# A change to a kernel

A Trainium2 kernel in Tile. Each change is traced through the code before it is run; then its result is given, and at the end why.

## The inputs

From the reference program:

~~~python
D_MODEL = 2048
BATCH = 1
SEQ = 256
DEPTH = 1
N_BRANCH = 4
BRANCH_W = 512
ML_HEADS = 4
ML_DQK = 64
ML_DV = 128
ML_CHUNK = 128
ML_CONV = 3
ATT_WINDOW = (128, 512, 2048)
ATT_DIL = (1, 4, 16)
ATT_NGROUP = 3
ATT_HEADS = 8
ATT_DH = 64
ATT_W = ATT_NGROUP * ATT_HEADS * ATT_DH
SG_CHUNK = 128
SG_GROUPS = 4
SG_DG = BRANCH_W // SG_GROUPS
POOL_WINDOWS = (2, 4, 8, 16)
POOL_DG = BRANCH_W // len(POOL_WINDOWS)
N_EGROUPS = 4
EXP_PER_GROUP = 8
N_EXPERTS = N_EGROUPS * EXP_PER_GROUP
TOP_K = 2
D_EXPERT = 512
MOE_BLOCK = 128
ALPHA = (2.0 * DEPTH) ** 0.25
BETA = (8.0 * DEPTH) ** -0.25
LN_EPS = 1e-5
NEG = -1e30
IN_SIZES = (ML_HEADS * ML_DQK, ML_HEADS * ML_DQK, ML_HEADS * ML_DV, ML_HEADS * ML_DV, 2 * 2 * ML_HEADS,
            ATT_W, ATT_W, ATT_W, BRANCH_W, BRANCH_W, BRANCH_W)
D_IN = sum(IN_SIZES)
IN_SPLITS = tuple(int(c) for c in np.cumsum(IN_SIZES)[:-1])
kernel_name = "hybrid_bidir_mlstm_dilattn_sgmlp_pool_hmoe"
_first_inputs = setup_inputs
~~~

The reference program's inputs, by name, type and shape:

~~~text
x: float32 [1, 256, 2048]
w_in: float32 [1, 2048, 7696]
ml_conv_w: float32 [1, 3, 512]
ml_gate_b: float32 [1, 2, 2, 4]
ml_norm_w: float32 [1, 512]
sg_ln_g: float32 [1, 512]
sg_ln_b: float32 [1, 512]
sg_w: float32 [1, 4, 128, 128]
sg_b: float32 [1, 4, 128]
pool_w: float32 [1, 4, 128, 128]
pool_scale: float32 [1, 512]
w_gate: float32 [1, 2048, 8192]
b_gate: float32 [1, 8192]
w_branch: float32 [1, 4, 512, 2048]
w_out: float32 [1, 2048, 2048]
ln1_g: float32 [1, 2048]
ln1_b: float32 [1, 2048]
w_router_group: float32 [1, 2048, 4]
b_router_group: float32 [1, 4]
w_router_expert: float32 [1, 2048, 32]
b_router_expert: float32 [1, 32]
w_exp_gate: float32 [1, 32, 2048, 512]
w_exp_up: float32 [1, 32, 2048, 512]
w_exp_down: float32 [1, 32, 512, 2048]
ln2_g: float32 [1, 2048]
ln2_b: float32 [1, 2048]
~~~

## The kernel

This version passes the check below. Parts that the changes do not touch are left out, as marked.

~~~python
from contextlib import ExitStack
from itertools import count
import concourse.bass as bass
import concourse.tile as tile
from concourse import mybir
from concourse.bass import ds
from concourse.masks import make_identity
from concourse._compat import with_exitstack
F32 = mybir.dt.float32
F32R = mybir.dt.float32r
I32 = mybir.dt.int32
BF = mybir.dt.bfloat16
AF = mybir.ActivationFunctionType
OP = mybir.AluOpType
AX = mybir.AxisListType.X
PSUM = bass.MemoryType.PSUM
P = 128
T = 256
D = 2048
KT = D // P
NB = 4
NE = 32
CAP = 64
DE = 512
ALPHA = 2.0 ** 0.25
EPS = 1e-5
NEG = -1e30
MQ, MV, MO, AQ, AK, AV, SU, SV, PP = 0, 512, 1024, 1552, 3088, 4624, 6160, 6672, 7184
KC = 2
RAWN, SPLN = 6, 3
IN_ORDER = [MQ, MV, MO, SU, SV, PP] + [c + 512 * g for c in (AV, AK, AQ) for g in range(3)]
MIXERS = 0, 2, 3, 1
RINGS, LATE, RESIDUAL = (5, 8, 3, 1, 1), 8, 3
TURN = (0, 5), (1, 8), (2, 3), (3, 1), (4, 1)
LAST = (0, 512), (512, 512), (1024, 512), (1536, 256), (1792, 256)
EARLY = 25, 40, 3
AHEAD = (0, 6, 12), (0, 6, 12), (0, 8), ()
START = 40
@with_exitstack
def kernel_body(ctx: ExitStack, tc: tile.TileContext, a, out):
    nc = tc.nc
    V, S, G, PE = nc.vector, nc.scalar, nc.gpsimd, nc.tensor
    def pool(name, bufs=1, **kw):
        return ctx.enter_context(tc.tile_pool(name=name, bufs=bufs, **kw))
    loads_in_order = ExitStack()
    loads_in_order.enter_context(tc.manual_schedule(engines={mybir.EngineType.SP}))
    glob = pool("glob")
# ... lines 48 to 50 left out
    splp = dense.enter_context(tc.tile_pool(name="splp", bufs=SPLN))
    rawp = dense.enter_context(tc.tile_pool(name="rawp", bufs=RAWN))
    bigm = dense.enter_context(tc.tile_pool(name="bigm", bufs=1))
    big = bigx.enter_context(tc.tile_pool(name="big", bufs=1))
    pacc = pool("pacc", 2, space=PSUM)
    psm = pool("psm", 4, space=PSUM)
    def big_tile(tag, dt, name):
        return big.tile([P, 4096], dt, tag=tag, name=name)
    def mid_tile(tag, dt, name):
        return bigm.tile([P, 12 * T if tag[-1] == "a" else 4 * T + 8], dt, tag=tag, name=name)
    def sm(name):
        return psm.tile([P, 512], F32, tag="sm", name=name)
    def acc2(name):
        return pacc.tile([P, 1024], F32, tag="acc", name=name)
    bg = []
    def tick():
        while bg:
            try:
                next(bg[0])
                return
            except StopIteration:
                bg.pop(0)
    def drain():
        while bg:
            tick()
    zeros = splp.tile([P, P], mybir.dt.bfloat16, tag="lo", name="zeros")
# ... lines 77 to 81 left out
    xl = big_tile("b2", F32R, "xl").rearrange("p (k t) -> p k t", k=KT)
    def split(hi, lo, src):
        S.activation(hi, src, AF.Copy)
        V.tensor_tensor(lo, src, hi.bitcast(F32), op=OP.subtract)
    def load_x(k0, n):
        r = rawp.tile([P, n, T], F32, tag="raw", name="xraw")
        nc.sync.dma_start(r, a["xT"].rearrange("(p k) t -> p k t", p=P)[:, k0:k0 + n])
        split(xh[:, k0:k0 + n], xl[:, k0:k0 + n], r)
    def load_split(view, k0, c0, xload=False):
        w = 512
        r = rawp.tile([P, KC, w], F32, tag="raw", name="wraw")
        h = splp.tile([P, KC, w], F32R, tag="hi", name="whi")
        l = splp.tile([P, KC, w], F32R, tag="lo", name="wlo")
# ... lines 95 to 100 left out
        if xload and k0 == KT - 2 * KC:
            started.append(G.tensor_copy(glob.tile([1, 1], F32, name="mark"), r[0:1, 0, 0:1]).ins)
# ... lines 103 to 121 left out
    def side_load(dst, src):
        with tc.issue_after(started[0]):
            nc.gpsimd.dma_start(dst, src)
    def next_block():
        while len(ready) < SPLN - 1:
            spec = next(blocks, None)
            if spec is None:
                break
            ready.append(load_split(*spec))
        return ready.pop(0)
    def dense_T(nk, rh, rl):
        ps = acc2("ps_t")
        for k0 in range(0, nk, KC):
# ... lines 135 to 144 left out
        return ps
    def dense_N(nk, rh, rl, between=None, halves=False):
        ps = [acc2("ps_n")]
        if halves:
# ... lines 149 to 174 left out
    ident = glob.tile([P, P], F32, name="ident")
    epsc = glob.tile([P, 1], F32, name="epsc")
    cols = glob.tile([P, 116], F32, name="cols")
# ... lines 178 to 181 left out
    wr = glob.tile([P, KT, 36], F32, tag="wr", name="wr")
    wrs = glob.tile([P, 2, 36], F32, name="wrs")
    g1k = glob.tile([P, KT], F32, name="g1k")
    b1k = glob.tile([P, KT], F32, name="b1k")
    rbias = glob.tile([1, 36], F32, name="rbias")
    def constants():
# ... lines 188 to 190 left out
        rows = rawp.tile([116, P], F32, tag="raw", name="rows")
# ... lines 192 to 201 left out
    def router_constants():
# ... lines 203 to 210 left out
        ones = rawp.tile([P, P], F32, tag="raw", name="ones")
        G.memset(ones, 1.0)
        wtmp = rawp.tile([P, KT, 36], F32, tag="raw", name="wtmp")
# ... lines 214 to 226 left out
    vap = pool_x.enter_context(tc.tile_pool(name="vap", bufs=1, side="right"))
    va = vap.tile([P, 3, 2, 512], F32, name="va")
    mixx = ExitStack()
    mix = mixx.enter_context(tc.tile_pool(name="mix", bufs=1, side="right"))
# ... lines 231 to 238 left out
    def conv_silu():
        for m in range(4):
            V.tensor_scalar(qk[:, m], qkp[:, m, 0:256], convw[:, m:m + 1], None, op0=OP.mult)
            for j in (1, 2):
                V.scalar_tensor_tensor(qk[:, m], qkp[:, m, j:j + 256], convw[:, 4 * j + m:4 * j + m + 1], qk[:, m],
                                       op0=OP.mult, op1=OP.add)
            yield
        S.activation(m5[:, 1032:2056], m5[:, 1032:2056], AF.Silu)
        V.tensor_scalar(m5[:, 1032:1544], m5[:, 1032:1544], 0.125, None, op0=OP.mult)
    NR = 64
    rt_ = lambda n: mix.tile([NR, T], F32, tag=n, name=n)
    gs = mix.tile([16, T], F32, name="gs")
    wgr = mix.tile([P, KT, 16], F32, name="wgr")
    wgs = mix.tile([P, KT, 48], F32R, name="wgs")
# ... lines 253 to 259 left out
        pg = sm("ps_gates")
# ... lines 261 to 267 left out
    acol = mix.tile([P, 2, NR], F32, name="acol")
    fcol = mix.tile([P, 2, NR], F32, name="fcol")
    def mlstm():
        zi, zf = rt_("zi"), rt_("zf")
        gb = mix.tile([NR, 2], F32, name="gb")
# ... lines 273 to 284 left out
        S.activation(e, e, AF.Exp, scale=-1.0)
        V.tensor_scalar(w, e, 1.0, None, op0=OP.add)
        yield
        S.activation(y, w, AF.Ln)
        V.tensor_scalar(w, w, 1.0, None, op0=OP.subtract)
        V.tensor_scalar(den, w, 0.0, None, op0=OP.is_equal)
        V.tensor_tensor(w, w, den, op=OP.add)
        yield
        V.tensor_tensor(y, y, den, op=OP.add)
        V.reciprocal(w, w)
        V.tensor_tensor(y, y, w, op=OP.mult)
        V.tensor_tensor(y, y, e, op=OP.mult)
        yield
        lf = den
        V.scalar_tensor_tensor(lf, zf, 0.0, y, op0=OP.min, op1=OP.subtract)
# ... lines 300 to 304 left out
        on = rt_("e")
        G.memset(on, 1.0)
        bc = rt_("w")
        V.tensor_tensor_scan(bc, on, fl2, 0.0, op0=OP.mult, op1=OP.add)
        aa = zi2
        V.tensor_tensor(aa, zi2, bc, op=OP.subtract)
        yield
        mm = rt_("y")
        V.tensor_tensor_scan(mm, aa, aa, 0.0, op0=OP.max, op1=OP.max)
        flr = rt_("fl2")
        V.tensor_tensor(flr, bc, mm, op=OP.add)
        S.activation(flr, flr, AF.Exp, scale=-1.0)
# ... lines 317 to 322 left out
        nm2 = mix.tile([P, T], F32R, name="nm2")
        twohot = mix.tile([P, NR], F32R, name="twohot")
# ... lines 325 to 333 left out
        stat = mix.tile([P, 8, 6], F32, name="stat")
        mv = mix.tile([P, 8, 2], F32, name="mv")
        sT, pT = {}, {}
        def weights(h, d):
            if d == 0:
# ... lines 339 to 343 left out
                sT[h] = mix.tile([P, 2, T], F32, tag="sT", name="sT", bufs=2)
# ... lines 345 to 348 left out
            for s in range(2):
                lo, hi = (s * P, T) if d == 0 else (0, (s + 1) * P)
                e1 = mix.tile([P, T], F32, tag="e1", name="e1", bufs=4)
# ... lines 352 to 359 left out
        def values(h, d):
# ... lines 361 to 368 left out
            for t in range(2):
                o = psn[:, t * 129:(t + 1) * 129]
                dn = mix.tile([P, 1], F32, tag="dn", name="dn", bufs=4)
# ... lines 372 to 389 left out
        rstd = mix.tile([P, 8], F32, name="rstd")
# ... lines 391 to 397 left out
        for h in range(4):
# ... lines 399 to 402 left out
            yt = mix.tile([P, T], F32, tag="yt", name="yt", bufs=2)
            V.scalar_tensor_tensor(yt, pt[:, :T], mlnw[:, h:h + 1], so[:, h], op0=OP.mult, op1=OP.mult)
            split(yh[:, 0, h], yl[:, 0, h], yt)
    sgw = mix.tile([P, 4, P], F32, name="sgw")
    sgr = {n: mix.tile([P, 512], F32, name=n) for n in ("sg_ln_g", "sg_ln_b", "sg_b")}
    def sg_constants():
        side_load(sgw, a["sg_wT"])
        for n, dst in sgr.items():
            r = rawp.tile([1, 512], F32, tag="raw", name="sgrow")
            side_load(r, a[n].rearrange("(o c) -> o c", o=1))
            G.partition_broadcast(dst, r)
            yield
    def spatial_gating():
        sstat = mix.tile([P, 2, 6], F32, name="sstat")
        smv = mix.tile([P, 2, 2], F32, name="smv")
        srs = mix.tile([P, 2], F32, name="srs")
# ... lines 419 to 429 left out
        for g in range(4):
# ... lines 431 to 433 left out
            yt = mix.tile([P, T], F32, tag="yt", name="yt", bufs=2)
# ... lines 435 to 439 left out
    pw = mix.tile([P, 4, P], F32, name="pw")
    pp = mix.tile([P, 4, 272], F32, name="pp")
    def pooling():
        ti = mix.tile([P, T], F32, name="ti")
        with tc.issue_after(started[0]):
            G.iota(ti, pattern=[[1, T]], base=0, channel_multiplier=0, allow_small_or_imprecise_dtypes=True)
        for g in range(4):
            h = 1 << g
            cnt = mix.tile([P, T], F32, tag="cnt", name="cnt")
            ct = mix.tile([P, T], F32, tag="ct", name="ct")
# ... lines 450 to 455 left out
            while w < 2 * h:
                n -= w
                nx = mix.tile([P, 272], F32, tag="win", name="win", bufs=2)
# ... lines 459 to 461 left out
            dd = mix.tile([P, T], F32, tag="ct", name="dd")
# ... lines 463 to 467 left out
            yt = mix.tile([P, T], F32, tag="yt", name="yt", bufs=2)
# ... lines 469 to 497 left out
    def v_rows(g, vT):
        for s in range(2):
            pt = sm("pt_v")
            for m in range(4):
                PE.transpose(pt[:, m * P:(m + 1) * P], vT[:, m, s * P:(s + 1) * P], ident)
            S.activation(va[:, g, s], pt, AF.Copy)
            yield
    for g in range(3):
        ps = dense_T(KT, xh, xl)
        vT = rawp.tile([P, 4, T], F32, tag="raw", name="vT")
# ... lines 508 to 513 left out
    att = attx.enter_context(tc.tile_pool(name="att", bufs=1, side="right", reuse_waits="tile"))
    jrow = att.tile([P, T], F32, name="jrow")
    nd = att.tile([P, 2, 512], F32, name="nd")
    icol = att.tile([P, 2], F32, name="icol")
    def distances():
# ... lines 519 to 527 left out
        for s in range(2):
            dist = att.tile([P, T], F32, tag="yta", name="dist", bufs=2)
# ... lines 530 to 534 left out
            dint = att.tile([P, P], I32, tag="dint", name="dint", bufs=2)
            V.tensor_copy(dint, dist[:, s * P:(s + 1) * P])
            for g, msk in ((1, 3), (2, 15)):
                o = nd[:, s, T + P * (g - 1):T + P * g]
                dm = att.tile([P, P], I32, tag="dint", name="dm", bufs=2)
                V.tensor_scalar(dm, dint, msk, None, op0=OP.bitwise_and)
                dmf = att.tile([P, P], F32, tag="sc", name="dmf", bufs=2)
# ... lines 542 to 548 left out
    qa, ka = (bigm.tile([P, 12, T], F32, tag=tag, name=nm) for tag, nm in (("m5a", "qa"), ("m6a", "ka")))
    q2 = [bigm.tile([P, 3, T], F32R, tag=tag, name="q2") for tag in ("m5b", "m6b")]
    k2 = att.tile([P, 2, 3, 2, T], F32R, name="k2")
# ... lines 552 to 561 left out
    def attention():
        sc, pT = {}, {}
        def parts(hp):
            S.activation(q2[0], qa[:, hp:12:4], AF.Copy)
            G.tensor_tensor(q2[1], qa[:, hp:12:4], q2[0].bitcast(F32), op=OP.subtract)
            for j in range(2):
                pr = slice(64 * j, 64 * j + 64)
                S.activation(k2[pr, 0, :, j], ka[pr, hp:12:4], AF.Copy)
                G.tensor_tensor(k2[pr, 1, :, j], ka[pr, hp:12:4], k2[pr, 0, :, j].bitcast(F32), op=OP.subtract)
        def scores(hp, s):
# ... lines 572 to 581 left out
            for j in range(2):
                slope = 2.0 ** (-(2 * hp + j + 1) / 3.0)
                t = att.tile([P, 512], F32, tag="sc", name="sc", bufs=2)
# ... lines 585 to 588 left out
                st = att.tile([P, 4], F32, tag="st", name="st", bufs=4)
# ... lines 590 to 594 left out
        def turn(hp, s, j):
            if s == 0:
                pT[hp, j] = att.tile([P, 2, 512], F32, tag="pT", name="pT", bufs=3)
            ptp = sm("pt_p")
            for b in range(4):
                PE.transpose(ptp[:, b * P:(b + 1) * P], sc[hp, s, j][:, b * P:(b + 1) * P], ident)
            S.activation(pT[hp, j][:, s], ptp, AF.Copy)
        def outputs(hp):
# ... lines 603 to 613 left out
            yt = att.tile([P, T], F32, tag="yta", name="yta", bufs=2)
# ... lines 615 to 632 left out
    rings, x1p, xk_p, ys_p, xe_p, hs_p, ex_p = [], [], [], [], [], [], []
    w1v = a["w_exp_gate"].rearrange("e (p k) f -> e p (k f)", p=P)
    w3v = a["w_exp_up"].rearrange("e (p k) f -> e p (k f)", p=P)
    w2v = a["w_exp_down"].rearrange("e (p k) c -> e p k c", p=P)
# ... lines 637 to 650 left out
    loads = list(expert_loads())
    loaded = {}
    used = [0]
    def places():
        turn = [i for i in TURN for i in [i[0]] * i[1]]
        slot = lambda i: rings[i].tile([P, 2048], F32, tag="er", name="er")
        for i in turn:
            yield slot(i)
        yield ys_p[0].tile([P, 2048], F32, tag="ys", name="er_ys")
        for s in range(2):
            yield x1p[0].tile([P, D], F32, tag=f"x1{s}", name="er_x1")
        while True:
            for i in turn:
                yield slot(i)
    place = places()
    issued = count()
    def prefetch():
        i, t = next(issued), next(place)
        src = loads[i]
        nc.sync.dma_start(t if len(src.shape) == 2 else t[:, :src.shape[1] * src.shape[2]].rearrange("p (k c) -> p k c", k=src.shape[1]), src)
        loaded[i] = t
    def eload():
        while used[0] not in loaded:
            prefetch()
        used[0] += 1
        return loaded.pop(used[0] - 1)
    def early():
        for i in range(EARLY[1]):
            if i >= EARLY[0] and (i - EARLY[0]) % EARLY[2] == 0:
                prefetch()
            yield
    def quarters(t):
        return [t[:, q * 4 * T:(q + 1) * 4 * T].rearrange("p (k t) -> p k t", k=4) for q in range(t.shape[1] // (4 * T))]
    bg.append(attention())
    gat = att
    for db in range(4):
        mer = gat.tile([P, 4 * T], F32, tag="mer", name="mer")
        for i, n in enumerate(MIXERS):
            ps = dense_T(KT, xh, xl)
            sig = gat.tile([P, 4 * T], F32, tag="sig", name="sig")
# ... lines 691 to 705 left out
        if db == 0:
            attx.close()
            pool_x.close()
            rings.append(pool("ring_e", RINGS[0], side="right", reuse_waits="tile"))
            gatx = ExitStack()
            gat = gatx.enter_context(tc.tile_pool(name="gat", bufs=1, side="right", reuse_waits="tile"))
# ... lines 712 to 715 left out
    bigx.close()
    x1p.append(pool("x1p", side="right", reuse_waits="tile"))
    rings.append(pool("ring_a", RINGS[1], side="right", reuse_waits="tile"))
    x1 = [x1p[0].tile([P, D], F32, tag=f"x1{s}", name="x1") for s in range(2)]
    def bcast_row(dst, src, row):
        nc.gpsimd.dma_start(row, src.rearrange("(o c) -> o c", o=1))
        G.partition_broadcast(dst, row)
    stat = glob.tile([P, 2, 5, 6], F32, name="lstat")
    def ln_stats(s):
        mv = glob.tile([P, 2], F32, tag="lmv", name="lmv", bufs=2)
        rs = glob.tile([P, 2], F32, tag="lrs", name="lrs", bufs=2)
        V.bn_aggr(mv, stat[:, s, 0:4])
        S.activation(rs[:, 0:1], mv[:, 1:2], AF.Sqrt, bias=epsc)
        V.reciprocal(rs[:, 0:1], rs[:, 0:1])
        V.scalar_tensor_tensor(rs[:, 1:2], mv[:, 0:1], -1.0, rs[:, 0:1], op0=OP.mult, op1=OP.mult)
        return mv, rs
    wrp = ExitStack()
    wrt = wrp.enter_context(tc.tile_pool(name="wrt", bufs=1))
    wr2 = wrt.tile([P, 12, 72], F32R, name="wr2")
    split(wr2[:, :, 0:36], wr2[:, :, 36:72], wr[:, 0:12])
    stack = glob.tile([72, 36], F32, name="stack")
    V.tensor_tensor(stack, ident[0:72, 0:36], ident[0:72, 36:72], op=OP.add)
    pl, pl2 = sm("ps_lg"), sm("ps_lg2")
    last = [None]
    def router_products(c):
        yield
        for j in range(0, 4, 2):
# ... lines 743 to 747 left out
            xt = rawp.tile([P, 2, 2, T], F32R, tag="raw", name="x1T")
# ... lines 749 to 755 left out
        if c == 2:
            S.activation(glob.tile([P, 1], F32, tag="warm", name="warm"), stat[:, 0, 2, 1:2], AF.Sqrt, bias=epsc, scale=0.0)
            lgt = rawp.tile([72, T], F32, tag="raw", name="lgt")
# ... lines 759 to 763 left out
    def last_router_products(s):
        pt = sm("pt_x1")
        for i in range(4):
            PE.transpose(pt[:, i * P:(i + 1) * P], x1[s][:, (12 + i) * P:(13 + i) * P], ident)
        xt = splp.tile([P, 512], F32, tag="lo", name="x1T")
        S.activation(xt, pt, AF.Copy)
        for i in range(4):
            last[0] = PE.matmul(pl[:, 36 * s:36 * s + 36], xt[:, i * P:(i + 1) * P], wr[:, 12 + i],
                                start=False, stop=(i == 3), skip_group_check=True)
    for c in range(4):
        cc = slice(512 * c, 512 * (c + 1))
# ... lines 775 to 787 left out
    dense.close()
    xe_p.append(pool("xep", reuse_waits="tile"))
    ys_p.append(pool("ysp", reuse_waits="tile"))
    rings.append(pool("ring_b", RINGS[2], reuse_waits="tile"))
    xk_p.append(pool("xkp", reuse_waits="tile"))
    hs_p.append(pool("hsp", reuse_waits="tile"))
    for i, n in enumerate(RINGS[3:]):
        rings.append(pool(f"ring_c{i}", n, reuse_waits="tile"))
    rt = pool("rt", 1, reuse_waits="tile")
    ex_p.append(pool("ex", 1, reuse_waits="tile"))
    iv = rt.tile([P, NE], F32, name="iv")
    i64 = rt.tile([P, CAP], F32, name="i64")
    onesb = rt.tile([P, P], BF, name="onesb")
    upper = rt.tile([P, P], BF, name="upper")
# ... lines 802 to 805 left out
    lg = rt.tile([P, 2, 36], F32, name="lg")
    for s in range(2):
        V.scalar_tensor_tensor(lg[:, s], pl[:, s * 36:(s + 1) * 36], rss[s][:, 0:1], wrs[:, 1], op0=OP.mult, op1=OP.add)
    xk = xk_p[0].tile([P, 2, KT, P], F32, name="xk")
# ... lines 810 to 813 left out
    r1 = lambda n: rt.tile([P, 2, 1], F32, name=n)
    def first_max(src, n, nm):
        mx, ix = r1("mx" + nm), r1("ix" + nm)
        eq = rt.tile([P, 2, n], F32, name="eq" + nm)
        V.tensor_reduce(mx, src, axis=AX, op=OP.max)
        for s in range(2):
            V.scalar_tensor_tensor(eq[:, s], src[:, s], mx[:, s], iv[:, :n], op0=OP.is_equal, op1=OP.mult)
        V.tensor_reduce(ix, eq, axis=AX, op=OP.min)
        return mx, ix
    wrf = wr.rearrange("p k c -> p (k c)")
# ... lines 824 to 826 left out
    products_in_order = ExitStack()
    products_in_order.enter_context(tc.manual_schedule(engines={mybir.EngineType.PE}))
    def keep_clock(t, n=1):
        n_ = t.shape[1] * t.shape[2]
        for i in range(n):
            PE.matmul(junk[0:n_], t.rearrange("p s e -> p (s e)"), wrf[:, 0:512], start=True, stop=True)
    keep_clock(lg, 2)
    gmx, gix = first_max(lg[:, :, 0:4], 4, "g")
    gneg = rt.tile([P, 2, 4], F32, name="gneg")
    for s in range(2):
        V.tensor_scalar(gneg[:, s], iv[:, :4], gix[:, s], NEG, op0=OP.not_equal, op1=OP.mult)
    le = rt.tile([P, 2, NE], F32, name="le")
# ... lines 839 to 842 left out
    oh1 = rt.tile([P, 2, NE], F32, name="oh1")
    V.tensor_tensor(oh1, iv[:, None, :].to_broadcast([P, 2, NE]), ix1.to_broadcast([P, 2, NE]), op=OP.is_equal)
    keep_clock(oh1)
    le2 = rt.tile([P, 2, NE], F32, name="le2")
# ... lines 847 to 849 left out
    asg = rt.tile([P, 2, NE], BF, name="asg")
# ... lines 851 to 856 left out
    pos = rt.tile([P, 2, NE], F32, name="pos")
    V.scalar_tensor_tensor(pos.rearrange("p s e -> p (s e)"), pp_[:, 0:64], 1.0, asg.rearrange("p s e -> p (s e)"),
                           op0=OP.add, op1=OP.mult)
    wts = rt.tile([P, 2, NE], F32, name="wts")
    cnt = rt.tile([1, NE + 1], I32, name="cnt")
    def route_weights():
        pe4 = rt.tile([P, 2, 4], F32, name="pe4")
# ... lines 864 to 866 left out
        V.tensor_reduce(psel, pe4, axis=AX, op=OP.add)
        V.reciprocal(psel, psel)
        ex, w1s, w2s = r1("ex"), r1("w1s"), r1("w2s")
        V.tensor_tensor(ex, mx2, mx1, op=OP.subtract)
        S.activation(ex, ex, AF.Exp)
        V.tensor_scalar(w1s, ex, 1.0, None, op0=OP.add)
        V.reciprocal(w1s, w1s)
        V.tensor_tensor(w2s, ex, w1s, op=OP.mult)
        V.tensor_tensor(w1s, w1s, psel, op=OP.mult)
        V.tensor_tensor(w2s, w2s, psel, op=OP.mult)
# ... lines 877 to 880 left out
        for s in range(2):
            PE.matmul(pc[:, 0:NE], onesb, asg[:, s], start=(s == 0), stop=(s == 1))
        V.tensor_copy(cnt[:, 0:NE], pc[0:1, 0:NE])
        V.tensor_reduce(cnt[:, NE:NE + 1], pc[0:1, 0:NE], axis=AX, op=OP.max)
    rows2, quarter = [], ex_p[0].tile([24, 4], F32, name="quarter")
    def load_rows():
        r = next(place)
        rows, hi = r[0:24, 0:512], r[0:24, 512:1024]
        for i in range(6):
            nc.gpsimd.dma_start(rows.rearrange("(c i) x -> i c x", i=6)[i],
                                a["ln2_b" if i % 2 else "ln2_g"].rearrange("(m c) -> m c", c=512))
        for j, k in enumerate(("ln1_g", "ln1_b")):
            nc.gpsimd.dma_start(r[24 + 4 * j:28 + 4 * j, 0:512], a[k].rearrange("(m c) -> m c", c=512))
        six = ident[0:24, 0:24].rearrange("p (c i) -> p c i", i=6)
        V.tensor_reduce(quarter, six, axis=AX, op=OP.add)
        sel = ex_p[0].tile([24, 1], F32, name="sel")
        V.tensor_reduce(sel, six[:, :, 2:4], axis=mybir.AxisListType.XY, op=OP.add)
        V.tensor_scalar(sel, sel, -1.0, None, op0=OP.mult)
        S.activation(hi.bitcast(F32R), rows, AF.Copy)
        rows2.append(glob.tile([24, 512], F32R, tag="wr", name="rows2"))
        V.scalar_tensor_tensor(rows2[0], hi, sel, rows, op0=OP.mult, op1=OP.add)
        return r[0:32, 0:512]
    def row(rows, i):
        pg = sm("ps_ln")
        n = rows.shape[0]
        PE.matmul(pg, ident[:n, i:i + 1].to_broadcast([n, P]), rows, start=True, stop=True)
        return pg
    g2 = []
    def ln2_scale():
        pgs = []
        for c in range(4):
            pgs.append(row(g2[0][0:4, 0:512], c))
            yield
        for c in range(4):
            S.activation(g2[0][:, 512 * c:512 * (c + 1)], pgs[c], AF.Copy)
        yield
    def residual(rows):
        for c in range(4):
            cc = slice(512 * c, 512 * (c + 1))
            pg = row(rows, 24 + c)
            for s in range(2):
                pr = sm("ps_r")
                V.scalar_tensor_tensor(pr.rearrange("p (q k) -> p q k", k=KT),
                                       xk[:, s, :, 32 * c:32 * (c + 1)].rearrange("p k q -> p q k"), ALPHA,
                                       pg.rearrange("p (q k) -> p q k", k=KT), op0=OP.mult, op1=OP.mult)
                V.tensor_tensor(acc[s][:, cc], acc[s][:, cc], pr, op=OP.add)
            yield
            pg = row(rows, 28 + c)
            for s in range(2):
                V.scalar_tensor_tensor(acc[s][:, cc], pg, ALPHA, acc[s][:, cc], op0=OP.mult, op1=OP.add)
            yield
    def affine(i, o, src, k):
        if i % 2:
            return S.activation(o, src, AF.Identity, bias=b1k[:, k:k + 1], scale=g1k[:, k:k + 1])
        return V.tensor_scalar(o, src, g1k[:, k:k + 1], b1k[:, k:k + 1], op0=OP.mult, op1=OP.add)
    def late_block(e, b):
        pcol = ex_p[0].tile([P, 2, 2], F32, tag="pcol", name="pcol")
        V.tensor_scalar(pcol[:, 0, :, None], pos[:, :, ds(e, 1)], float(b * CAP), None, op0=OP.subtract)
        V.tensor_copy(pcol[:, 1, :, None], wts[:, :, ds(e, 1)])
        hst = hs_p[0].tile([P, 2, DE], F32, tag="hs", name="hs_l")
        oh, ow = (hst[:, 1, o:o + 2 * CAP].rearrange("p (s c) -> p s c", s=2) for o in (4 * CAP, 6 * CAP))
        for s in range(2):
            V.tensor_scalar(oh[:, s], i64, pcol[:, 0, s:s + 1], None, op0=OP.is_equal)
            V.tensor_scalar(ow[:, s], oh[:, s], pcol[:, 1, s:s + 1], None, op0=OP.mult)
        xe = rings[2].tile([P, KT, CAP], F32, tag="er", name="xe_l")
        for k in range(0, KT, 8):
            pd = sm("ps_dl")
            for j in range(8):
                for s in range(2):
                    PE.matmul(pd[:, j * CAP:(j + 1) * CAP], xk[:, s, k + j], oh[:, s], start=(s == 0), stop=(s == 1))
            for j in range(8):
                affine(k // 8, xe[:, k + j], pd[:, j * CAP:(j + 1) * CAP], k + j)
        gu = acc2("gu_l")
        for wv, o0 in ((w1v, 0), (w3v, 512)):
            for k0 in range(0, KT, 2):
                wt = rings[2].tile([P, 1024], F32, tag="er", name="er_l")
                nc.scalar.dma_start(wt, wv[ds(e, 1), :, k0 * DE:(k0 + 2) * DE].rearrange("e p f -> (e p) f"))
                for k in range(2):
                    PE.matmul(gu[:CAP, o0:o0 + 512], xe[:, k0 + k], wt[:, k * DE:(k + 1) * DE],
                              start=(k0 + k == 0), stop=(k0 + k == KT - 1))
        hs = hst[:, 0]
        S.activation(hs[:CAP], gu[:CAP, 0:512], AF.Silu)
        V.tensor_tensor(hs[:CAP], hs[:CAP], gu[:CAP, 512:1024], op=OP.mult)
        hsk = hs[:CAP].rearrange("p (f k) -> p k f", k=4)
        pt = sm("pt_l")
        for k in range(4):
            PE.transpose(pt[:, k * CAP:(k + 1) * CAP], hsk[:, k], ident[:CAP, :CAP])
        hT = hst[:, 1, :4 * CAP].rearrange("p (k c) -> p k c", k=4)
        V.tensor_copy(hT.rearrange("p k c -> p (k c)"), pt[:, :4 * CAP])
        pt = sm("pt_l2")
        for s in range(2):
            PE.transpose(pt[:CAP, s * P:(s + 1) * P], ow[:, s], ident)
        cb = ex_p[0].tile([P, 2 * P], F32, tag="cb", name="cb_l")
        V.tensor_copy(cb[:CAP], pt[:CAP, :2 * P])
        for hf in range(2):
            py = acc2("py_l")
            for k in range(4):
                wt = rings[2].tile([P, 1024], F32, tag="er", name="er_l")
                nc.scalar.dma_start(wt, w2v[ds(e, 1), :, k, hf * 1024:(hf + 1) * 1024].rearrange("e p c -> (e p) c"))
                for c in range(2):
                    PE.matmul(py[:CAP, c * 512:(c + 1) * 512], hT[:, k], wt[:, c * 512:(c + 1) * 512],
                              start=(k == 0), stop=(k == 3))
            ys = rings[2].tile([P, 1024], F32, tag="er", name="ys_l")
            V.tensor_copy(ys[:CAP], py[:CAP])
            for s in range(2):
                for c in range(2):
                    pc = sm("ps_cl")
                    PE.matmul(pc, cb[:CAP, s * P:(s + 1) * P], ys[:CAP, c * 512:(c + 1) * 512], start=True, stop=True)
                    o = acc[s][:, hf * 1024 + c * 512:hf * 1024 + (c + 1) * 512]
                    V.tensor_tensor(o, o, pc, op=OP.add)
    def dispatch(p):
        oh = ex_p[0].tile([P, 2, 2, CAP], F32, tag="oh", name="oh", bufs=2)
        eg = slice(2 * p, 2 * p + 2)
        V.tensor_tensor(oh, i64[:, None, None, :].to_broadcast([P, 2, 2, CAP]),
                        pos[:, :, eg, None].to_broadcast([P, 2, 2, CAP]), op=OP.is_equal)
        xe = xe_p[0].tile([P, KT, 2, CAP], F32, tag="xe", name="xe")
        return xe, oh
    lastxe = [None, None]
    def dispatch_part(p, k):
        xe, oh = keep[p]
        pd = sm("ps_d")
        for j in range(4):
            for s in range(2):
                PE.matmul(pd[:, j * P:(j + 1) * P], xk[:, s, k + j], oh[:, s].rearrange("p e c -> p (e c)"),
                          start=(s == 0), stop=(s == 1))
        for j in range(4):
            lastxe[k // 4 % 2] = affine(k // 4, xe[:, k + j].rearrange("p e c -> p (e c)"), pd[:, j * P:(j + 1) * P], k + j)
    def gate_up(p, beside):
        gu = acc2("gu")
        for i, o0 in enumerate((0, 512)):
            for k0 in range(0, KT, 2):
                for f in beside.get(8 * i + k0 // 2, ()):
                    f()
                xe = keep[p][0]
                if k0 % 4 == 0:
                    wt = [eload() for j in range(2)]
                for k in range(k0, k0 + 2):
                    for j in range(2):
                        PE.matmul(gu[64 * j:64 * j + 64, o0:o0 + 512], xe[:, k, j],
                                  wt[j][:, k % 4 * DE:(k % 4 + 1) * DE], start=(k == 0), stop=(k == KT - 1))
        hst = hs_p[0].tile([P, 2, DE], F32, tag="hs", name="hs")
        hs = hst[:, 0]
        S.activation(hs, gu[:, 0:512], AF.Silu)
        V.tensor_tensor(hs, hs, gu[:, 512:1024], op=OP.mult)
        return hst
    def turn_hidden(hst):
        hT = hst[:, 1].rearrange("p (k c) -> p k c", k=4)
        hsk = hst[:, 0].rearrange("p (f k) -> p k f", k=4)
        pt = sm("pt_hs")
        for k in range(4):
            PE.transpose(pt[:, k * P:(k + 1) * P], hsk[:, k], ident)
        S.activation(hT.rearrange("p k c -> p (k c)"), pt, AF.Copy)
        return hT
    def turn_places(p):
# ... lines 1035 to 1042 left out
        cb = ex_p[0].tile([P, 2 * P], F32R, tag="cb", name="cb")
        V.tensor_copy(cb, pt[:, :2 * P])
        ws = ex_p[0].tile([P, 1], F32, tag="ws", name="ws", bufs=2)
        for j in range(2):
            V.tensor_copy(ws[64 * j:64 * j + 64], pt[64 * j:64 * j + 64, 2 * P + j:2 * P + j + 1])
        return cb, ws
    def weighed(src, ws, t):
        yh, yl = t[:, 0, 0:src.shape[1]], t[:, 1, 0:src.shape[1]]
        S.activation(yh, src, AF.Copy, scale=ws)
        V.scalar_tensor_tensor(yl, src, ws, yh.bitcast(F32), op0=OP.mult, op1=OP.subtract)
        return yh, yl
    def scale_last(c, w):
        for s in range(2):
            o = acc[s][:, c:c + w]
            V.tensor_tensor(o, o, g2[0][:, c:c + w], op=OP.mult)
    def combine(c, ys, cb, w=512, first=False, last=False):
        pcs = []
        for s in range(2):
            pcs.append(sm("ps_c")[:, 0:w])
            for i in range(2):
                PE.matmul(pcs[s], cb[:, s * P:(s + 1) * P], ys[i], start=(i == 0), stop=(i == 1))
        for s in range(2):
            o = acc[s][:, c:c + w]
            if first:
                V.tensor_copy(o, pcs[s])
            else:
                V.tensor_tensor(o, o, pcs[s], op=OP.add)
            if last:
                V.bn_stats(stat[:, s, LAST.index((c, w))], o)
        if last and (c, w) != LAST[-1]:
            scale_last(c, w)
    def down(hT):
        py = [acc2("py") for hf in range(2)]
        for k in range(4):
            wt = [eload() for j in range(2)]
            for c in range(4):
                for j in range(2):
                    PE.matmul(py[c // 2][64 * j:64 * j + 64, c % 2 * 512:(c % 2 + 1) * 512], hT[:, k, 64 * j:64 * j + 64],
                              wt[j][:, c * 512:(c + 1) * 512], start=(k == 0), stop=(k == 3))
        return [py[c // 2][:, c % 2 * 512:(c % 2 + 1) * 512] for c in range(4)]
    def down_last(hT, cb, ws):
        before = None
        for i, (c, w) in enumerate(LAST):
            py = acc2("py")
            wt = [eload() for j in range(2)]
            for k in range(4):
                for j in range(2):
                    PE.matmul(py[64 * j:64 * j + 64, 0:w], hT[:, k, 64 * j:64 * j + 64],
                              wt[j][:, k * w:(k + 1) * w], start=(k == 0), stop=(k == 3))
            if before is not None:
                combine(*before, last=True)
            before = c, weighed(py[:, 0:w], ws, ys[:, i % 2]), cb, w
        combine(*before, last=True)
    NP = NE // 2
    keep = {}
    keep[0] = dispatch(0)
    pending = []
    def later(f):
        def g():
            with tc.issue_after(lastxe[0].ins), tc.issue_after(lastxe[1].ins):
                f()
        return g
    def finish():
        combine(*pending.pop(0))
    def late_places():
        while pending:
            finish()
        with tc.If(most > CAP):
            with tc.For_i(0, NE) as e:
                n = nc.values_load(cnt[0:1, ds(e, 1)], min_val=0, max_val=T)
                for b in range(1, T // CAP):
                    with tc.If(n > b * CAP):
                        late_block(e, b)
    acc = ys = None
    for p in range(NP):
        if p == LATE:
            most = nc.values_load(cnt[0:1, NE:NE + 1], min_val=0, max_val=T)
        last = p == NP - 1
        if p == LATE + 2:
            late_places()
        beside = {i: [finish] for i in range(1, 1 + len(pending))} if p else {i: [lambda k=k: dispatch_part(0, k) for k in ks]
                                                       for i, ks in ((0, (0, 4)), (2, (8,)), (4, (12,)))}
        if p == 0:
            beside[6] = [later(route_weights)]
        if p == RESIDUAL:
            res = residual(load_rows())
            beside |= {i: [lambda: next(res)] for i in range(4, 12)}
        if p == NP - 2:
            g2.append(next(place))
            nc.gpsimd.dma_start(g2[0][0:4, 0:512], a["ln2_g"].rearrange("(m c) -> m c", c=512))
            scale2 = ln2_scale()
            beside |= {i: [lambda: next(scale2)] for i in range(4, 9)}
        hst = gate_up(p, beside)
        if last:
            S.activation(glob.tile([P, 1], F32, tag="warm", name="warm2"), hst[:, 0, 0:1], AF.Sqrt, bias=epsc, scale=0.0)
            cb, ws = turn_places(p)
            junk = sm("junk2")
            xef = keep[p][0].rearrange("p k e c -> p (k e c)")
# ... lines 1141 to 1148 left out
        cb, ws = turn_places(p)
        dispatch_part(p + 1, 8)
        py = down(hT)
        if p == 0:
            ys = ys_p[0].tile([P, 2, 2, 512], F32R, tag="ys", name="ys")
            acc = [x1p[0].tile([P, D], F32, tag=f"x1{s}", name="acc") for s in range(2)]
# ... lines 1155 to 1160 left out
    lmv = ex_p[0].tile([P, 2, 2], F32, name="lmv")
    lrs = ex_p[0].tile([P, 2], F32, name="lrs")
    lnb = ex_p[0].tile([P, 2], F32, name="lnb")
    col = ex_p[0].tile([P, 2, 4, 6], F32R, name="col")
    G.memset(col.bitcast(F32), 1.0)
    G.memset(col[:, :, :, 5].bitcast(F32), 0.0)
    ctx.enter_context(tc.manual_schedule(engines={mybir.EngineType.DVE, mybir.EngineType.SP}))
    for s in range(2):
        V.bn_aggr(lmv[:, s], stat[:, s])
    S.activation(lrs, lmv[:, :, 1], AF.Sqrt, bias=epsc)
    scale_last(*LAST[-1])
    V.reciprocal(lrs, lrs)
    V.scalar_tensor_tensor(lnb, lmv[:, :, 0], -1.0, lrs, op0=OP.mult, op1=OP.mult)
    for i in (0, 2):
        V.tensor_copy(col[:, :, :, i], lnb[:, :, None].to_broadcast([P, 2, 4]))
    V.tensor_tensor(col[:, :, :, 4], lnb[:, :, None].to_broadcast([P, 2, 4]), col[:, :, :, 0].bitcast(F32), op=OP.subtract)
    pt = sm("pt_col")
    for s in range(2):
        PE.transpose(pt[:24, s * P:(s + 1) * P], col[:, s].rearrange("p c i -> p (c i)").bitcast(F32), ident)
    lhs = hs_p[0].tile([24, 4, 2 * P], F32R, tag="hs", name="lhs")
# ... lines 1181 to 1185 left out
    for i in range(8):
        c, s = divmod(i, 2)
        cc = slice(512 * c, 512 * (c + 1))
        pg = sm("ps_b")
        PE.matmul(pg, lhs[:, c, s * P:(s + 1) * P], rows2[0], start=True, stop=True)
        o = acc[s][:, cc]
        V.scalar_tensor_tensor(o, o, lrs[:, s:s + 1], pg, op0=OP.mult, op1=OP.add)
        nc.sync.dma_start(out[s * P:(s + 1) * P, cc], o)
_SAME = ["w_in", "ml_conv_w", "ml_gate_b", "ml_norm_w", "sg_ln_g", "sg_ln_b", "sg_b", "pool_w", "pool_scale", "w_gate",
         "b_gate", "w_branch", "w_out", "ln1_g", "ln1_b", "w_router_group", "b_router_group", "w_router_expert",
         "b_router_expert", "w_exp_gate", "w_exp_up", "w_exp_down", "ln2_g", "ln2_b"]
def _layout(inputs):
    import numpy as _np
    arr = {n: _np.asarray(inputs[n])[0] for n in _SAME}
    arr["sg_b"] = arr["sg_b"].reshape(-1)
    x = _np.asarray(inputs["x"])[0]
    arr["x"] = x
    arr["xT"] = x.T
    arr["sg_wT"] = _np.asarray(inputs["sg_w"])[0].transpose(2, 0, 1)
    return {n: _np.ascontiguousarray(v) for n, v in arr.items()}
def kernel(**inputs):
# ... lines 1207 to 1213 left out
    for name, v in _layout(inputs).items():
        arrays[f"in_{name}_dram"] = v
        args[name] = nc.dram_tensor(f"in_{name}_dram", v.shape, _mybir.dt.from_np(v.dtype), kind="ExternalInput").ap()
    out = nc.dram_tensor("out_0_dram", (T, D), F32, kind="ExternalOutput").ap()
# ... lines 1218 to 1222 left out
~~~

## The check

Each version is built for the chip and then run in the instruction-level simulator with its race detector on. The run must end, and the outputs must be finite and agree with the reference within bounds. A version can fail by a data race, a semaphore race, a deadlock, NaN or inf, wrong values, a read of memory that it has not written, or a refusal by the build. The simulator fills memory that was never written with NaN and refuses most reads of bytes that still belong to an earlier tile. Tile gives a tile its slot at its first write; tiles of one tag take their slots in the order in which the code first writes them, while other ready work may be reordered; a deadlock over slots is found when the kernel is built.

## Change 1, to the kernel above

~~~diff
--- before.py
+++ after.py
@@ -179,7 +179,7 @@
     mlnw = cols[:, 64:68]
     plsc = cols[:, 68:72]
     convw = cols[:, 72:84]
-    wr = glob.tile([P, KT, 36], F32, tag="wr", name="wr")
+    wr = glob.tile([P, KT, 36], F32, name="wr")
     wrs = glob.tile([P, 2, 36], F32, name="wrs")
     g1k = glob.tile([P, KT], F32, name="g1k")
     b1k = glob.tile([P, KT], F32, name="b1k")
@@ -882,42 +882,49 @@
             PE.matmul(pc[:, 0:NE], onesb, asg[:, s], start=(s == 0), stop=(s == 1))
         V.tensor_copy(cnt[:, 0:NE], pc[0:1, 0:NE])
         V.tensor_reduce(cnt[:, NE:NE + 1], pc[0:1, 0:NE], axis=AX, op=OP.max)
-    rows2, quarter = [], ex_p[0].tile([24, 4], F32, name="quarter")
-    def load_rows():
-        r = next(place)
-        rows, hi = r[0:24, 0:512], r[0:24, 512:1024]
-        for i in range(6):
-            nc.gpsimd.dma_start(rows.rearrange("(c i) x -> i c x", i=6)[i],
-                                a["ln2_b" if i % 2 else "ln2_g"].rearrange("(m c) -> m c", c=512))
-        for j, k in enumerate(("ln1_g", "ln1_b")):
-            nc.gpsimd.dma_start(r[24 + 4 * j:28 + 4 * j, 0:512], a[k].rearrange("(m c) -> m c", c=512))
+    lnrow = wrf[0:36, 0:512]
+    rows2 = wrf[0:24, 0:512]
+    for i in range(6):
+        nc.gpsimd.dma_start(rows2.rearrange("(c i) x -> i c x", i=6)[i],
+                            a["ln2_b" if i % 2 else "ln2_g"].rearrange("(m c) -> m c", c=512))
+    for j, k in enumerate(("ln1_g", "ln1_b", "ln2_g")):
+        nc.gpsimd.dma_start(lnrow[24 + 4 * j:28 + 4 * j], a[k].rearrange("(m c) -> m c", c=512))
+    quarter = ex_p[0].tile([24, 4], F32, name="quarter")
+    sel = ex_p[0].tile([24, 1], F32, name="sel")
+    def ln_row(r):
+        pg = sm("ps_ln")
+        PE.matmul(pg, ident[:36, 24 + r:25 + r].to_broadcast([36, P]), lnrow, start=True, stop=True)
+        return pg
+    g2, rr, og = [], [], []
+    def ln2_rows():
+        pgs = []
+        for c in range(4):
+            pgs.append(ln_row(8 + c))
+            yield
+        while len(loads) - 1 not in loaded:
+            prefetch()
+        g2.append(next(place))
+        rr.append(next(place)[0:24].bitcast(F32R))
+        og.extend([next(place), next(place)])
+        for c in range(4):
+            S.activation(g2[0][:, 512 * c:512 * (c + 1)], pgs[c], AF.Copy)
         six = ident[0:24, 0:24].rearrange("p (c i) -> p c i", i=6)
         V.tensor_reduce(quarter, six, axis=AX, op=OP.add)
-        sel = ex_p[0].tile([24, 1], F32, name="sel")
         V.tensor_reduce(sel, six[:, :, 2:4], axis=mybir.AxisListType.XY, op=OP.add)
         V.tensor_scalar(sel, sel, -1.0, None, op0=OP.mult)
-        S.activation(hi.bitcast(F32R), rows, AF.Copy)
-        rows2.append(glob.tile([24, 512], F32R, tag="wr", name="rows2"))
-        V.scalar_tensor_tensor(rows2[0], hi, sel, rows, op0=OP.mult, op1=OP.add)
-        return r[0:32, 0:512]
-    def row(rows, i):
-        pg = sm("ps_ln")
-        n = rows.shape[0]
-        PE.matmul(pg, ident[:n, i:i + 1].to_broadcast([n, P]), rows, start=True, stop=True)
-        return pg
-    g2 = []
-    def ln2_scale():
-        pgs = []
-        for c in range(4):
-            pgs.append(row(g2[0][0:4, 0:512], c))
-            yield
-        for c in range(4):
-            S.activation(g2[0][:, 512 * c:512 * (c + 1)], pgs[c], AF.Copy)
-        yield
-    def residual(rows):
+        S.activation(rr[0][:, 512:1024], rows2, AF.Copy)
+        V.scalar_tensor_tensor(rr[0][:, 0:512], rr[0][:, 512:1024].bitcast(F32), sel, rows2, op0=OP.mult, op1=OP.add)
+        yield
+    def scaled(c, w, stats=False):
+        for s in range(2):
+            o = acc[s][:, c:c + w]
+            if stats:
+                V.bn_stats(stat[:, s, LAST.index((c, w))], o)
+            V.tensor_tensor(og[s][:, c:c + w], o, g2[0][:, c:c + w], op=OP.mult)
+    def residual():
         for c in range(4):
             cc = slice(512 * c, 512 * (c + 1))
-            pg = row(rows, 24 + c)
+            pg = ln_row(c)
             for s in range(2):
                 pr = sm("ps_r")
                 V.scalar_tensor_tensor(pr.rearrange("p (q k) -> p q k", k=KT),
@@ -925,7 +932,7 @@
                                        pg.rearrange("p (q k) -> p q k", k=KT), op0=OP.mult, op1=OP.mult)
                 V.tensor_tensor(acc[s][:, cc], acc[s][:, cc], pr, op=OP.add)
             yield
-            pg = row(rows, 28 + c)
+            pg = ln_row(4 + c)
             for s in range(2):
                 V.scalar_tensor_tensor(acc[s][:, cc], pg, ALPHA, acc[s][:, cc], op0=OP.mult, op1=OP.add)
             yield
@@ -942,7 +949,7 @@
         for s in range(2):
             V.tensor_scalar(oh[:, s], i64, pcol[:, 0, s:s + 1], None, op0=OP.is_equal)
             V.tensor_scalar(ow[:, s], oh[:, s], pcol[:, 1, s:s + 1], None, op0=OP.mult)
-        xe = rings[2].tile([P, KT, CAP], F32, tag="er", name="xe_l")
+        xe = rings[1].tile([P, KT, CAP], F32, tag="er", name="xe_l")
         for k in range(0, KT, 8):
             pd = sm("ps_dl")
             for j in range(8):
@@ -953,8 +960,8 @@
         gu = acc2("gu_l")
         for wv, o0 in ((w1v, 0), (w3v, 512)):
             for k0 in range(0, KT, 2):
-                wt = rings[2].tile([P, 1024], F32, tag="er", name="er_l")
-                nc.scalar.dma_start(wt, wv[ds(e, 1), :, k0 * DE:(k0 + 2) * DE].rearrange("e p f -> (e p) f"))
+                wt = rings[1].tile([P, 1024], F32, tag="er", name="er_l")
+                nc.sync.dma_start(wt, wv[ds(e, 1), :, k0 * DE:(k0 + 2) * DE].rearrange("e p f -> (e p) f"))
                 for k in range(2):
                     PE.matmul(gu[:CAP, o0:o0 + 512], xe[:, k0 + k], wt[:, k * DE:(k + 1) * DE],
                               start=(k0 + k == 0), stop=(k0 + k == KT - 1))
@@ -970,17 +977,17 @@
         pt = sm("pt_l2")
         for s in range(2):
             PE.transpose(pt[:CAP, s * P:(s + 1) * P], ow[:, s], ident)
-        cb = ex_p[0].tile([P, 2 * P], F32, tag="cb", name="cb_l")
+        cb = rings[0].tile([P, 2 * P], F32, tag="er", name="cb_l")
         V.tensor_copy(cb[:CAP], pt[:CAP, :2 * P])
         for hf in range(2):
             py = acc2("py_l")
             for k in range(4):
-                wt = rings[2].tile([P, 1024], F32, tag="er", name="er_l")
-                nc.scalar.dma_start(wt, w2v[ds(e, 1), :, k, hf * 1024:(hf + 1) * 1024].rearrange("e p c -> (e p) c"))
+                wt = rings[1].tile([P, 1024], F32, tag="er", name="er_l")
+                nc.sync.dma_start(wt, w2v[ds(e, 1), :, k, hf * 1024:(hf + 1) * 1024].rearrange("e p c -> (e p) c"))
                 for c in range(2):
                     PE.matmul(py[:CAP, c * 512:(c + 1) * 512], hT[:, k], wt[:, c * 512:(c + 1) * 512],
                               start=(k == 0), stop=(k == 3))
-            ys = rings[2].tile([P, 1024], F32, tag="er", name="ys_l")
+            ys = rings[1].tile([P, 1024], F32, tag="er", name="ys_l")
             V.tensor_copy(ys[:CAP], py[:CAP])
             for s in range(2):
                 for c in range(2):
@@ -1051,10 +1058,6 @@
         S.activation(yh, src, AF.Copy, scale=ws)
         V.scalar_tensor_tensor(yl, src, ws, yh.bitcast(F32), op0=OP.mult, op1=OP.subtract)
         return yh, yl
-    def scale_last(c, w):
-        for s in range(2):
-            o = acc[s][:, c:c + w]
-            V.tensor_tensor(o, o, g2[0][:, c:c + w], op=OP.mult)
     def combine(c, ys, cb, w=512, first=False, last=False):
         pcs = []
         for s in range(2):
@@ -1070,7 +1073,7 @@
             if last:
                 V.bn_stats(stat[:, s, LAST.index((c, w))], o)
         if last and (c, w) != LAST[-1]:
-            scale_last(c, w)
+            scaled(c, w)
     def down(hT):
         py = [acc2("py") for hf in range(2)]
         for k in range(4):
@@ -1080,7 +1083,17 @@
                     PE.matmul(py[c // 2][64 * j:64 * j + 64, c % 2 * 512:(c % 2 + 1) * 512], hT[:, k, 64 * j:64 * j + 64],
                               wt[j][:, c * 512:(c + 1) * 512], start=(k == 0), stop=(k == 3))
         return [py[c // 2][:, c % 2 * 512:(c % 2 + 1) * 512] for c in range(4)]
+    def late_places():
+        with tc.If(most > CAP):
+            with tc.For_i(0, NE) as e:
+                n = nc.values_load(cnt[0:1, ds(e, 1)], min_val=0, max_val=T)
+                for b in range(1, T // CAP):
+                    with tc.If(n > b * CAP):
+                        late_block(e, b)
+            for c, w in LAST[:-2]:
+                scaled(c, w, True)
     def down_last(hT, cb, ws):
+        pass
         before = None
         for i, (c, w) in enumerate(LAST):
             py = acc2("py")
@@ -1089,9 +1102,12 @@
                 for j in range(2):
                     PE.matmul(py[64 * j:64 * j + 64, 0:w], hT[:, k, 64 * j:64 * j + 64],
                               wt[j][:, k * w:(k + 1) * w], start=(k == 0), stop=(k == 3))
+            if i == len(LAST) - 1:
+                late_places()
+            y = weighed(py[:, 0:w], ws, ys[:, i % 2])
             if before is not None:
                 combine(*before, last=True)
-            before = c, weighed(py[:, 0:w], ws, ys[:, i % 2]), cb, w
+            before = c, y, cb, w
         combine(*before, last=True)
     NP = NE // 2
     keep = {}
@@ -1104,34 +1120,21 @@
         return g
     def finish():
         combine(*pending.pop(0))
-    def late_places():
-        while pending:
-            finish()
-        with tc.If(most > CAP):
-            with tc.For_i(0, NE) as e:
-                n = nc.values_load(cnt[0:1, ds(e, 1)], min_val=0, max_val=T)
-                for b in range(1, T // CAP):
-                    with tc.If(n > b * CAP):
-                        late_block(e, b)
     acc = ys = None
     for p in range(NP):
         if p == LATE:
             most = nc.values_load(cnt[0:1, NE:NE + 1], min_val=0, max_val=T)
         last = p == NP - 1
-        if p == LATE + 2:
-            late_places()
         beside = {i: [finish] for i in range(1, 1 + len(pending))} if p else {i: [lambda k=k: dispatch_part(0, k) for k in ks]
                                                        for i, ks in ((0, (0, 4)), (2, (8,)), (4, (12,)))}
         if p == 0:
             beside[6] = [later(route_weights)]
         if p == RESIDUAL:
-            res = residual(load_rows())
+            res = residual()
             beside |= {i: [lambda: next(res)] for i in range(4, 12)}
-        if p == NP - 2:
-            g2.append(next(place))
-            nc.gpsimd.dma_start(g2[0][0:4, 0:512], a["ln2_g"].rearrange("(m c) -> m c", c=512))
-            scale2 = ln2_scale()
-            beside |= {i: [lambda: next(scale2)] for i in range(4, 9)}
+        if last:
+            rows = ln2_rows()
+            beside |= {i: [lambda: next(rows)] for i in (4, 5, 6, 7, 10)}
         hst = gate_up(p, beside)
         if last:
             S.activation(glob.tile([P, 1], F32, tag="warm", name="warm2"), hst[:, 0, 0:1], AF.Sqrt, bias=epsc, scale=0.0)
@@ -1164,11 +1167,11 @@
     col = ex_p[0].tile([P, 2, 4, 6], F32R, name="col")
     G.memset(col.bitcast(F32), 1.0)
     G.memset(col[:, :, :, 5].bitcast(F32), 0.0)
-    ctx.enter_context(tc.manual_schedule(engines={mybir.EngineType.DVE, mybir.EngineType.SP}))
+    ctx.enter_context(tc.manual_schedule(engines={mybir.EngineType.SP}))
     for s in range(2):
         V.bn_aggr(lmv[:, s], stat[:, s])
     S.activation(lrs, lmv[:, :, 1], AF.Sqrt, bias=epsc)
-    scale_last(*LAST[-1])
+    scaled(*LAST[-1])
     V.reciprocal(lrs, lrs)
     V.scalar_tensor_tensor(lnb, lmv[:, :, 0], -1.0, lrs, op0=OP.mult, op1=OP.mult)
     for i in (0, 2):
@@ -1187,8 +1190,8 @@
         c, s = divmod(i, 2)
         cc = slice(512 * c, 512 * (c + 1))
         pg = sm("ps_b")
-        PE.matmul(pg, lhs[:, c, s * P:(s + 1) * P], rows2[0], start=True, stop=True)
-        o = acc[s][:, cc]
+        PE.matmul(pg, lhs[:, c, s * P:(s + 1) * P], rr[0][:, 0:512], start=True, stop=True)
+        o = og[s][:, cc]
         V.scalar_tensor_tensor(o, o, lrs[:, s:s + 1], pg, op0=OP.mult, op1=OP.add)
         nc.sync.dma_start(out[s * P:(s + 1) * P, cc], o)
 _SAME = ["w_in", "ml_conv_w", "ml_gate_b", "ml_norm_w", "sg_ln_g", "sg_ln_b", "sg_b", "pool_w", "pool_scale", "w_gate",
~~~

### Trace

1. Hunks in order.
 - `wr` loses `tag="wr"`.
 - `load_rows`, `row` and `ln2_scale` go. Nine Pool DMAs now write `wrf[0:36, 0:512]`. `ln_row`, `ln2_rows` and `scaled` are new. `g2`, `rr` and two `og` come from `place`.
 - `residual` reads `ln_row(c)` and `ln_row(4 + c)`.
 - `late_block`: `xe_l`, weights and `ys_l` move to `rings[1]`, `cb_l` to `rings[0]`, weight DMAs to SP.
 - `scale_last` becomes `scaled` (acc to `og`).
 - `late_places` moves from p = 10 into `down_last` at i = 4. `weighed` now precedes `combine`.
 - Main loop: `last` gets beside keys 4, 5, 6, 7, 10.
 - Tail: manual schedule on SP only; the matmul reads `rr[0][:, 0:512]` and the output is `og`.

2. The rows in `wr`. `wrf` is [128, 576], so 36 x 512 fits. Six DMAs fill partitions i, i+6, i+12, i+18 for i = 0..5, which is 0..23. Then j = 0, 1, 2 fill 24..27 (ln1_g), 28..31 (ln1_b), 32..35 (ln2_g). `ident[:36, 24 + r:25 + r]` selects row 24+r: r = 0..3 ln1_g, 4..7 ln1_b, 8..11 ln2_g. All 36 contracted rows are written, so no NaN times zero occurs. DRAM to SBUF from Pool without a cast is legal.

3. Does anything still need the router weights? `last_router_products` and the printed `keep_clock` calls read `wr` before the DMAs in program order, so Tile records a write-after-read. Any read after p = 3 would have held up `rows2` before, since `rows2` then took the `wr` slot. A `keep_clock` in between would put finite data into a junk bank. Space in `glob` does not grow: both tiles shared one slot sized to `wr`.

4. Where do `g2`, `rr`, `og` land? Loads per pair: 16 gate/up + 8 down = 24. The last has 16 + 10 = 26, total 15·24 + 26 = 386, indices 0..385. Places 0..17 are the turn, 18 is ys, 19 and 20 are x1; from 21 on the turn index is (n-21) mod 18. Load 385 is 364 mod 18 = 4, ring 0. So `g2` = 5, `rr` = 6, `og` = 7 and 8, all in ring 1 (turn 5..12, eight slots).

5. Can `g2` get its slot? Key 10 is i = 1, k0 = 4. Loads 360..369 have been used by then, and the `while` traces 370..385. Ring 1 then holds 368, 369 and 370..375. `g2` takes the slot of 368 and `rr` that of 369, both read at i = 1, k0 = 0..3, ahead in PE order. `og` takes those of 370 and 371, read at k0 = 4..7; its first write is only in `down_last`. Loads 370..385 replace 352..367, whose reads all precede. The following `eload` finds 370 in `loaded`. No cycle.

6. Four `ps_ln` tiles are held from key 4 to key 10, filling the four `psm` slots. Does something in between need one? Pending combines sit at keys 1 onward; the lines that fill `pending` are left out. The old code overlaid keys 4.. at p = 3 and p = 14 without losing a combine, and a lost one would give wrong values, so at most three are pending in those pairs. The last pair has no `dispatch_part` beside it. At key 10 ScalarE copies free all four. The generator has 4 + 1 yields and five keys; `residual` has eight and eight.

7. `rr[0]` is a [24, 2048] F32R view. ScalarE writes columns 512:1024, VectorE writes 0:512 from that, `sel` and `rows2`. Both halves needed are written as F32R before the tail matmul with F32R `lhs`. `sel` and `quarter` are written at key 10, before the tail.

8. The moved late block, values. At i = 4 pieces 0, 1, 2 were combined at i = 1, 2, 3. Piece 3 is weighed and waiting; piece 4 is in PSUM. The If adds late outputs to all 2048 columns of `acc`, then `LAST[:-2]`, i.e. pieces 0..2, gets fresh `bn_stats` and `og`. `acc` is unscaled because `scaled` writes `og`, so that is valid. Pieces 3 and 4 take stats and scale after the If, and piece 4's scale is in the tail. Every column of `og` is written once or rewritten, and with right data.

9. Slots inside the If. `hs` has one buffer: the last reads of `hT` are the piece-4 matmuls, traced before `late_places`, so `hs_l` can take it. `cb` of the last pair is live, but `cb_l` now sits in ring 0, where 381..383 are finished. Ring 1 has 8 - 4 = 4 slots: one for `xe_l`, three for weights and `ys_l`; the old ring had three.

10. PSUM in the If. `acc` tag has two slots; piece 4's `py` holds one until `weighed`, traced after the If, has read it. Piece 3's was read by `weighed` at i = 3. `gu_l` and both `py_l` need one at a time: `gu_l` is read out before `py_l` starts, and `ys_l` copies each `py_l`. If slots rotated strictly and `weighed` stayed behind the If, the second would wait on `py` forever. They do not: the earlier `pl, pl2` are held in the four-slot `sm` tag while many later `sm` tiles pass by, and the allocator takes slots from a free pool. That closes it. `sm` tiles in the block are short-lived; `junk2` use is in left-out lines, but even held it leaves three.

11. Does `weighed` before `combine` clash over `ys`? Piece 4 uses `ys[:, 0]`; piece 3 waiting uses `ys[:, 1]`. Piece 2 used half 0 and was combined at i = 3. No overlap.

12. `late_block` DMAs on SP: tile destinations, weights in DRAM, plain copy, legal on that queue. They follow loads 384 and 385, whose slots were free long before. The Trainium skill says DMA order comes from the completion semaphore (DMA: Bandwidth & Descriptors); Tile emits those waits for each tile. `most` is loaded at p = 8 and merely lives longer. `xk`, `pos`, `wts` and `i64` are in pools still open and are not overwritten.

13. Tail: without DVE manual order, each step still carries data edges: `bn_aggr`, Sqrt, `reciprocal`, `lnb`, `col`. `scaled(*LAST[-1])` precedes the final op on `og` through its bytes. Output slices 512·c lie inside `og`, with columns 1536..2047 written as two 256 pieces.

14. Weighing. No fault was found. The riskiest access is `gu_l`/`py_l` while piece 4's `py` is live; it closes on `gu_l` being consumed by `V.tensor_tensor(hs[:CAP], ..., gu[:CAP, 512:1024])` and on the free-pool slots. Next is `og` in ring 1, leaving four slots. Left-out lines around `pending` and `junk2` keep a small risk. The forecast is a pass.

Verdict before the run: it passes the check (chance of passing: 82 in 100).

### Result

The version deadlocked.

~~~text
DeadlockException: Deadlock detected!
Tile xe_l_14917 (needed by I-14881, BassTileConditionalBlock from kernel.py::1087) is waiting for a slot of tag 'er' of pool 'ring_a' (bufs=8); only 4 of that tag's slots are held (by er_14731, er_14732, er_14733, er_14734), but this control-flow block can't start until as many are free as its body uses.
If the tiles on a line above must be live at the same time, raise bufs= for their tag or give some of them another tag.
  line 1221, in kernel: with _tile.TileContext(nc, schedule_with_timeline_sim=True) as tc:
~~~

## Trying a fix

The message says that the conditional needs slots of tag 'er' of `ring_a` (bufs=8) beyond the four not held. Places 386 to 389 of `place` are `g2`, `rr` and two `og`, all in ring 1 and read in the tail, so those four stay held. Moving the tiles of `late_block` to `rings[1]` set it off: its body makes many `er` tiles and likely counts all eight slots. Step 9 counted only simultaneously live tiles. A repair can supply a wholly free ring; ring 2 last took loads 376 to 378, read by pieces 0 and 1. The same slip stands in PSUM: `gu_l` and two `py_l` can count both `acc` slots, while piece 4's `py` holds one until `weighed` has read it. It must run first.

~~~diff
--- before.py
+++ after.py
@@ -950,5 +950,5 @@
             V.tensor_scalar(oh[:, s], i64, pcol[:, 0, s:s + 1], None, op0=OP.is_equal)
             V.tensor_scalar(ow[:, s], oh[:, s], pcol[:, 1, s:s + 1], None, op0=OP.mult)
-        xe = rings[1].tile([P, KT, CAP], F32, tag="er", name="xe_l")
+        xe = rings[2].tile([P, KT, CAP], F32, tag="er", name="xe_l")
         for k in range(0, KT, 8):
             pd = sm("ps_dl")
@@ -961,5 +961,5 @@
         for wv, o0 in ((w1v, 0), (w3v, 512)):
             for k0 in range(0, KT, 2):
-                wt = rings[1].tile([P, 1024], F32, tag="er", name="er_l")
+                wt = rings[2].tile([P, 1024], F32, tag="er", name="er_l")
                 nc.sync.dma_start(wt, wv[ds(e, 1), :, k0 * DE:(k0 + 2) * DE].rearrange("e p f -> (e p) f"))
                 for k in range(2):
@@ -983,10 +983,10 @@
             py = acc2("py_l")
             for k in range(4):
-                wt = rings[1].tile([P, 1024], F32, tag="er", name="er_l")
+                wt = rings[2].tile([P, 1024], F32, tag="er", name="er_l")
                 nc.sync.dma_start(wt, w2v[ds(e, 1), :, k, hf * 1024:(hf + 1) * 1024].rearrange("e p c -> (e p) c"))
                 for c in range(2):
                     PE.matmul(py[:CAP, c * 512:(c + 1) * 512], hT[:, k], wt[:, c * 512:(c + 1) * 512],
                               start=(k == 0), stop=(k == 3))
-            ys = rings[1].tile([P, 1024], F32, tag="er", name="ys_l")
+            ys = rings[2].tile([P, 1024], F32, tag="er", name="ys_l")
             V.tensor_copy(ys[:CAP], py[:CAP])
             for s in range(2):
@@ -1103,7 +1103,7 @@
                     PE.matmul(py[64 * j:64 * j + 64, 0:w], hT[:, k, 64 * j:64 * j + 64],
                               wt[j][:, k * w:(k + 1) * w], start=(k == 0), stop=(k == 3))
+            y = weighed(py[:, 0:w], ws, ys[:, i % 2])
             if i == len(LAST) - 1:
                 late_places()
-            y = weighed(py[:, 0:w], ws, ys[:, i % 2])
             if before is not None:
                 combine(*before, last=True)
~~~

The three slots of ring 2 and the five of ring 0 have no reader after piece 4's products, and the early `weighed` frees both `acc` slots. Piece 4 writes half 0 of `ys`, combined for piece 2 already, while piece 3 keeps half 1. No space is added. The remaining risk is a held `sm` tile such as `junk2` in left-out lines, or SP's manual order around the loop. A pass is likely. Chance of passing: 80 in 100.

The patched version passed the check.

The run confirms that the patched block gets its slots and that the outputs agree; the version was not run on a chip. The patch cures the fault and adds no order beyond `weighed` ahead of the block. Neither move was tested alone, so the need for the `acc` move is unproven. It gives up the change's use of `rings[1]` and its larger ring. What the body counts was inferred, as "likely" says.

## Why change 1 failed

The rule that decides the case is in the message: a control-flow block cannot start until as many slots of a tag are free as its body uses. The count is capped at the ring's slots, since the passing kernel runs the same body, with 27 ring tiles in each `late_block` call, in a ring of three. Before the change the block ran at p = 10 in `rings[2]`, with no long-lived tile there.

On a chip. The build stops while the instructions are being ordered, so no program exists and nothing reaches a chip.

The trace in hindsight. Step 9 went wrong: "Ring 1 has 8 - 4 = 4 slots: one for `xe_l`, three for weights and `ys_l`". Its count of free slots was right. It then assumed that the body could recycle them tile by tile, as straight code does. Tile schedules the outer `tc.If` as one discrete unit, so the slots that its whole body uses had to be compared with what is free at its start.

Step 10 used the same assumption: "the allocator takes slots from a free pool" does not answer a block that likely needs both `acc` slots while piece 4's `py` awaits a read traced after it. Its remark on `junk2`, "even held it leaves three", has the same flaw: a held `sm` slot would have to be counted against what the whole body uses. Step 14 rested the pass on step 10 and on "leaving four slots". The place arithmetic of steps 4 and 5 holds on recount.

To carry over. When a control-flow block is moved or its tiles change pool, count for each tag the slots its whole body uses and compare them with the slots free at its start or already held by its own tiles, leaving out every slot held by another tile whose last read cannot run before the block, PSUM tags included.
